# A change to a kernel

A Trainium2 kernel in Tile. Each change is traced through the code before it is run; then its result is given, and at the end why.

## The inputs

From the reference program:

~~~python
D_MODEL = 1024
BATCH = 1
SEQ = 512
DEPTH = 1
CHUNK = 64
D_MIX = D_MODEL
HEAD_DIM = 64
D_RWKV = D_MIX // 2
D_SB = D_MIX - D_RWKV
H_RWKV = D_RWKV // HEAD_DIM
H_SB = D_SB // HEAD_DIM
DECAY_LORA = 64
ICLR_LORA = 64
GATE_LORA = 128
VRES_LORA = 32
C_RWKV = 3 * D_RWKV + DECAY_LORA + ICLR_LORA + GATE_LORA
C_IN = C_RWKV + 3 * D_SB
SB_BLOCK = 128
N_EXPERTS = 32
TOP_K = 4
D_FF_EXPERT = D_MODEL
SWIGLU_ALPHA = 1.702
SWIGLU_LIMIT = 7.0
MOE_BLOCK = 128
NORM_EPS = 1e-6
GN_EPS = 1e-5 * HEAD_DIM
L2_EPS = 1e-12
CONV_WIDTH_A = D_MODEL // 2
CONV_K = 3
N_HEADS = 8
N_KV_GROUPS = 2
HEADS_PER_GROUP = N_HEADS // N_KV_GROUPS
ATTN_WIDTH = N_HEADS * HEAD_DIM
KV_WIDTH = N_KV_GROUPS * HEAD_DIM
CMP_BLOCK = 32
CMP_STRIDE = 16
SEL_BLOCK = 64
N_SEL = 16
WINDOW = 512
Q_BLOCK = 128
N_NSA_BRANCH = 3
ROPE_THETA = 10000.0
D_FF = 2816
N_MERGE = 2
EPS = 1e-6
NEG = -1e30
FORCE = 1e9
IN_COLS = sum(SPLIT_SIZES)
_drawn_inputs = setup_inputs
def setup_inputs(seed=0):
    out = dict(first_inputs(seed))
    for name, value in second_inputs(seed + 1).items():
        if name != "x":
            out[name + "_2"] = value
    return out
def setup_inputs(seed=0):
    import zlib
    import numpy as np
    out = dict(_drawn_inputs(seed))
    spreads = {}
    factors = {'norm1_g': 4.444,
     'decay_up': 2.854,
     'iclr_a0': 3.349,
     'k_k': 15.176,
     'lnx_w': 29.619,
     'lnx_b': 28.436,
     'q_norm_g': 6.024,
     'k_norm_g': 8.0,
     'sb_out_g': 18.217,
     'router_b': 15.018,
     'exp_b1': 8.0,
     'exp_b2': 25.41,
     'norm1_g_2': 3.165,
     'q_norm_g_2': 34.812,
     'k_norm_g_2': 34.208,
     'cmp_k_pe_2': 23.743,
     'cmp_v_pe_2': 33.072,
     'norm2_g_2': 15.36,
     'ffn_conv_b_2': 22.551,
     'norm2_g': 4.672}
    for name, (base, spread) in spreads.items():
        noise = np.random.default_rng([zlib.crc32(name.encode()), seed]).standard_normal(out[name].shape)
        drawn = base * np.exp(spread * noise) if base else spread * noise
        out[name] = jnp.asarray(drawn.astype(out[name].dtype))
    for name, factor in factors.items():
        out[name] = (out[name] * factor).astype(out[name].dtype)
    return out
~~~

## The kernel

This version passes the check below. Parts that the changes do not touch are left out, as marked.

~~~python
from contextlib import ExitStack
import concourse.bass as bass
import concourse.tile as tile
from concourse import mybir
from concourse._compat import with_exitstack
F32 = mybir.dt.float32
F32R = mybir.dt.float32r
BF = mybir.dt.bfloat16
I32 = mybir.dt.int32
U32 = mybir.dt.uint32
AF = mybir.ActivationFunctionType
OP = mybir.AluOpType
# ... lines 13 to 16 left out
D = 1024
NT = T // 128
KD = D // 128
CH = 64
NCH = T // CH
NE = 32
CAP = 96
# ... lines 24 to 57 left out
class Ker:
# ... lines 59 to 83 left out
    def mm(self, out, l, r, start=True, stop=True):
        self.nc.tensor.matmul(out, l, r, start=start, stop=stop, skip_group_check=True)
# ... lines 86 to 89 left out
    def split(self, h, l, src, eng=None):
        self.nc.scalar.copy(h, src)
# ... lines 92 to 246 left out
    def bcast_row(self, dst, ps, m, q, tag="bc", bufs=1):
        p = ps.tile([128, 512], F32, name=tag, tag=tag, bufs=bufs)
        self.mm(p, self.ones[32 * q:32 * q + 1, :], m[32 * q:32 * q + 1, :])
        self.nc.scalar.copy(dst, p)
    def phase_a(self):
        nc, a, tc, mm = self.nc, self.a, self.tc, self.mm
# ... lines 253 to 264 left out
        x = Q2.rearrange("p a b c d -> p (a b c d)").rearrange("p (i d) -> p i d", d=D)
        xn = Q1.rearrange("p a b c d -> p (a b c d)")[:, 0:NT * D].rearrange("p (i d) -> p i d", d=D)
        self.sel4 = self.cp.tile([4, 128], F32, name="sel4")
        nc.vector.tensor_copy(self.sel4.rearrange("p (q r) -> p q r", q=4),
                              self.ident[0:4, 0:4].unsqueeze(2).to_broadcast([4, 4, 32]))
# ... lines 270 to 292 left out
        rs = self.rstd_rows(pre, x, D, xn)
        for i in range(NT):
            nc.vector.tensor_scalar(xn[:, i, :], x[:, i, :], rs[:, i:i + 1], None, op0=OP.mult)
        for k in range(KD):
# ... lines 297 to 299 left out
            self.act(hH[:, k, :], t, AF.Identity, bias=sc[:, k:k + 1], scale=sc[:, 8 + k:9 + k])
# ... lines 301 to 354 left out
        for h in range(4):
            p = P("mm", 3)
            mm(p, iu[64:128, h * 128:(h + 1) * 128], lo[64:128, :])
            self.act(aT[:, h, :], p, AF.Sigmoid, bias=self.col("iclr_a0", h))
# ... lines 359 to 396 left out
        def headnorm(p, g, dst, pool, ps, tags=("hnq", "hnr", 1)):
# ... lines 398 to 402 left out
            self.act(r, p2, AF.Ln, bias=self.eps6, scale=1.0 / 64)
# ... lines 404 to 417 left out
        for h in range(4):
            vt = pp.tile([128, T], F32, name="vt", bufs=2)
            nc.scalar.copy(vt, proj(wchunk(2816 + 128 * h), 0))
# ... lines 421 to 447 left out
        def norm_heads(h, q):
# ... lines 449 to 461 left out
            self.act(r, p[:, :n], AF.Ln, bias=self.epsg, scale=1.0 / 64)
# ... lines 463 to 477 left out
        for c in range(NCH):
            PM = ch.tile([128, 8, 128], F32, name="PM", tag="PM", bufs=2)
            for s_ in range(2):
# ... lines 481 to 483 left out
                nc.vector.tensor_mul(pair(PM)[:, :, s_], p.rearrange("p (u t) -> p u t", t=128),
                                     self.pmask[:, None, :].to_broadcast([128, 4, 128]))
# ... lines 486 to 489 left out
            nc.scalar.copy(BK, p.rearrange("p (u t) -> p u t", t=64))
# ... lines 491 to 494 left out
            nc.scalar.copy(UV[64:128], p[64:128].rearrange("p (u t) -> p u t", t=64))
# ... lines 496 to 499 left out
            nc.scalar.copy(R, p[0:64].rearrange("p (u t) -> p u t", t=64))
# ... lines 501 to 511 left out
            if c + 1 < NCH:
# ... lines 513 to 522 left out
                nc.vector.tensor_mul(Sn, st.unsqueeze(2).to_broadcast([128, 4, 2, 64]),
                                     lm[:, :, c, :].unsqueeze(3).to_broadcast([128, 4, 2, 64]))
                Sc = ch.tile([128, 4, 64], F32, name="Sc", bufs=1)
                nc.gpsimd.tensor_mul(Sc, st, lam[:, :, c:c + 1].to_broadcast([128, 4, 64]))
# ... lines 527 to 533 left out
            nc.scalar.copy(YT[:, :, c * 64:(c + 1) * 64], p[:, 256:512].rearrange("p (h t) -> p h t", t=64))
# ... lines 535 to 547 left out
    def init_lists(self):
# ... lines 549 to 557 left out
        h2d = self.h2d = self.dr.tile([T + CAP, D], F32, name="h2d")
        acc = self.acc = self.dr.tile([T + CAP, D], F32, name="acc")
        for d, r0, r1 in ((h2d, T, T + CAP), (acc, 0, T + CAP)):
            nz = (r1 - r0) * D // (128 * 256)
            nc.sync.dma_start(d[r0:r1].rearrange("r d -> (r d)").rearrange("(p n c) -> p n c", p=128, c=256),
                                zf[:, None, :].to_broadcast([128, nz, 256]))
    def chunk_inverse(self, RE, Q1, Q2, ET, P):
        nc, mm, U = self.nc, self.mm, 64
# ... lines 566 to 589 left out
        for s in range(31):
# ... lines 591 to 593 left out
            nc.vector.tensor_mul(tv, E[:, 0:s + 1, s:s + 1].to_broadcast([128, s + 1, n]),
                                 XD[:, s:s + 1, s + 1:32].to_broadcast([128, s + 1, n]))
# ... lines 596 to 617 left out
    def sb_heads(self, ch, P, qT, kT, V, yH, yL, headnorm):
        nc, mm = self.nc, self.mm
        for h in range(4):
# ... lines 621 to 623 left out
            for i in reversed(range(NT)):
# ... lines 625 to 627 left out
                for s_ in range(2):
# ... lines 629 to 633 left out
                    self.act(e[:, :n], e[:, :n], AF.Ln, bias=1.0)
# ... lines 635 to 663 left out
    def phase_r(self, RY, yH, yL):
        nc, a, mm = self.nc, self.a, self.mm
# ... lines 666 to 670 left out
        x = self.x = lp.tile([128, NT, D], F32, name="x")
# ... lines 672 to 688 left out
        g1 = t_.tile([128, D], F32, name="g1")
        s2 = t_.tile([128, D], F32, name="s2")
        g2 = t_.tile([128, D], F32, name="g2")
        nc.gpsimd.dma_start(g2, a["norm2_g"].to_broadcast([128, D]))
# ... lines 693 to 695 left out
        nc.gpsimd.dma_start(rb, a["router_b"].to_broadcast([128, NE]))
# ... lines 697 to 727 left out
        for k in range(KD):
            mm(p[:, 0:NE], sc[:, 0, k:k + 1].to_broadcast([128, 128]), rw[:, k, :], k == 0, k == KD - 1)
        nc.vector.tensor_add(rb, p[:, 0:NE], rb)
        nc.vector.tensor_mul(rw, rw, sc[:, 1, :].unsqueeze(2).to_broadcast([128, KD, NE]))
# ... lines 732 to 738 left out
        def route(i, lg):
# ... lines 740 to 746 left out
            nc.vector.tensor_tensor(oh, ef.unsqueeze(2).to_broadcast([128, 4, NE]),
                                    io[:, None, :].to_broadcast([128, 4, NE]), op=OP.is_equal)
# ... lines 749 to 757 left out
            self.act(gt, V8[:, 0:4], AF.Exp, bias=gs[:, 0:1], accum_out=gs[:, 1:2])
# ... lines 759 to 762 left out
            nc.vector.tensor_mul(t1, oh, p[:, None, 0:NE].to_broadcast([128, 4, NE]))
# ... lines 764 to 766 left out
            nc.vector.tensor_tensor(A, ic[:, None, :].to_broadcast([128, 4, CAP]),
                                    pos.unsqueeze(2).to_broadcast([128, 4, CAP]), op=OP.is_equal)
            B = t_.tile([128, 4, 2 * NE], F32, name="B", bufs=RB1)
            nc.vector.tensor_sub(pos, tf[:, i, :], pos)
            nc.vector.tensor_mul(B[:, :, 0:NE], oh, pos.unsqueeze(2).to_broadcast([128, 4, NE]))
            nc.vector.tensor_mul(B[:, :, NE:], oh, tid[:, i, :, 1].bitcast(F32).unsqueeze(2).to_broadcast([128, 4, NE]))
# ... lines 773 to 783 left out
        for i in range(NT):
# ... lines 785 to 791 left out
            ht = t_.tile([128, D], F32, name="h2r", bufs=2)
# ... lines 793 to 797 left out
            rs = self.rstd_small(t_, ss[:, 0:1], 1.0 / D, [128, 1], log=True)
# ... lines 799 to 802 left out
            for b in range(2):
# ... lines 804 to 806 left out
                nc.scalar.copy(hT[:, 4 * b:4 * b + 4, :], p.rearrange("p (k t) -> p k t", t=128))
# ... lines 808 to 822 left out
    def overflow_blocks(self):
        nc = self.nc
        ES = ExitStack()
        t_ = self.pool(ES, "ovb", side="right")
        rows = self.tokl.rearrange("s e o -> (s e) o")
        done = []
        for i in range(NT):
            for j in range(4):
                st = nc.gpsimd.indirect_dma_start(
                    out=rows, out_offset=bass.IndirectOffsetOnAxis(ap=self.rowi[:, i, j:j + 1], axis=0),
                    in_=self.tid[:, i, j, :], in_offset=None)
                self.order(st, self.gathered)
                for d in done:
                    self.tc.declare_no_dep(st.ins, d.ins, reason="different rows")
                done.append(st)
        cnt = self.cnt
        nb = t_.tile([128, NE], F32, name="nb")
        nc.vector.tensor_scalar(nb, cnt, float(CAP), None, op0=OP.is_gt)
        for m in range(2, NPL // CAP):
            nc.vector.scalar_tensor_tensor(nb, cnt, float(m * CAP), nb, op0=OP.is_gt, op1=OP.add)
        cs = []
        for j in range(2):
            c_ = t_.tile([128, 16 + NE], F32, name=f"cs{j}")
            nc.vector.memset(c_[:, 0:16], 0.0)
            cs.append(c_)
        nc.vector.tensor_copy(cs[0][:, 16:], nb)
        for j, d in enumerate((1, 2, 4, 8, 16)):
            nc.vector.tensor_add(cs[1 - j % 2][:, 16:], cs[j % 2][:, 16:], cs[j % 2][:, 16 - d:16 + NE - d])
        incl = cs[1][:, 16:]
        ebm = t_.tile([128, NE], F32, name="ebm")
        nc.vector.tensor_scalar(ebm, incl, self.pio, None, op0=OP.is_le)
        eb = t_.tile([128, 2], F32, name="eb")
        nc.vector.reduce_sum(eb[:, 0:1], ebm, axis=AX)
        nc.vector.tensor_scalar(eb[:, 0:1], eb[:, 0:1], float(NE - 1), None, op0=OP.min)
        nc.vector.tensor_mul(ebm, ebm, nb)
        nc.vector.reduce_sum(eb[:, 1:2], ebm, axis=AX)
        nc.vector.tensor_sub(eb[:, 1:2], self.pio, eb[:, 1:2])
        nc.vector.tensor_scalar(eb[:, 1:2], eb[:, 1:2], 1.0, float(CAP), op0=OP.add, op1=OP.mult)
        nc.vector.tensor_scalar(eb[:, 1:2], eb[:, 1:2], float(NPL - CAP), None, op0=OP.min)
        ebi = t_.tile([128, 2], I32, name="ebi")
        nc.vector.tensor_copy(ebi, eb)
        ebd = self.dr.tile([128, 2], I32, name="ebd")
        nc.gpsimd.dma_start(ebd, ebi)
        nc.gpsimd.dma_start(self.ovr[:, 0:256], ebd.rearrange("p (o c) -> o (p c)", o=1))
        nc.vector.tensor_copy(self.novr, incl[0:1, NE - 1:NE])
        ES.close()
    def weights(self):
        L1 = lambda e: [(e, 1, hb, m, kh) for hb in range(2) for m in range(2) for kh in range(2)]
        L2 = lambda e: [(e, 2, kh, cb, 0) for kh in range(2) for cb in range(2)]
        seq = self.seq = []
        for e in range(NE):
            seq += L1(e) + (L2(e - 1) if e else [])
            if e == NE - 2:
                seq += L2(e)
        del seq[-4:]
        seq += L2(NE - 1)
        self.at_ = {c: n for n, c in enumerate(seq)}
        self.raw, self.hl = {}, {}
    def load(self, n):
        if n < len(self.seq):
            e, layer, u, v, kh = self.seq[n]
            if layer == 1:
                src = self.a["exp_w1"][0][e, 512 * kh:512 * kh + 512, 512 * u + D * v:512 * u + D * v + 512]
            else:
                src = self.a["exp_w2"][0][e, 512 * u:512 * u + 512, 512 * v:512 * v + 512]
            two = n % RAW >= self.nraw
            w = self.raw[n] = (self.wp2 if two else self.wp).tile([128, 4, 512], F32, name="wraw", tag="wraw",
                                                                  bufs=RAW - self.nraw if two else self.nraw)
            self.nc.sync.dma_start(w, src.rearrange("(k p) c -> p k c", p=128))
    def wcut(self, n, eng=None):
        self.hl[n] = self.wsplit(self.raw.pop(n), eng)
    def cut(self, n, eng=None):
        if n < len(self.seq):
            if n not in self.hl:
                self.wcut(n, eng)
                self.load(n + RAW)
    def phase_b(self):
        nc, a, mm = self.nc, self.a, self.mm
        C = CAP
        ES, PS = self.WB, ExitStack()
# ... lines 903 to 911 stand in the diff
        bp = self.pool(ES, "moe", side="right")
        psum = self.pool(PS, "psb", space=PSUM)
        P = lambda tag, bufs: psum.tile([128, 512], F32, name=tag, tag=tag, bufs=bufs)
        T_ = lambda tag, n=512: bp.tile([C, n], F32, name=tag, tag=tag, bufs=MB[tag])
        braw = {}
        def bias_load():
            for n, (src, c0, tag, w) in enumerate((("exp_b1", 0, "gl", 512), ("exp_b1", D, "gl", 512), ("exp_b1", 512, "ln", 512),
                                                   ("exp_b1", D + 512, "ln", 512), ("exp_b2", 0, "ys", 1024))):
                t = T_(tag, w)
                for h in range(2):
                    nc.sync.dma_start(t[32 * h:32 * h + 32], a[src][0, :, c0:c0 + w])
# ... lines 923 to 929 stand in the diff
                p = P("tr", 2)
                mm(p, self.ones[32 * j + 64:32 * j + 65, :], self.mod[2][32 * j + 64:32 * j + 65, :])
                nc.scalar.copy(g2[:, 512 * j:512 * j + 512], p[:C])
        self.table("silu_and_others")
        w1, w2 = a["exp_w1"][0], a["exp_w2"][0]
        def gather(e):
            xg = T_("xg", D)
            self.gathered = nc.gpsimd.indirect_dma_start(out=xg, out_offset=None, in_=self.h2d,
                                         in_offset=bass.IndirectOffsetOnAxis(ap=self.tli[:, e:e + 1], axis=0))
            return xg
        def turn(src, b, c0):
            p = P("tr", 2)
            for k in range(4):
                nc.tensor.transpose(p[:, k * C:(k + 1) * C], src[:, c0 + k * 128:c0 + (k + 1) * 128], self.ident[:C, :C])
            return p[:, 0:4 * C].rearrange("p (k c) -> p k c", c=C), slice(4 * b, 4 * b + 4)
        def parts(t, dst, scale=1.0):
            pv, ks = t
            self.act(dst[0][:, ks, :], pv, AF.Copy, scale=scale)
            nc.vector.scalar_tensor_tensor(dst[1][:, ks, :], pv, scale, dst[0][:, ks, :].bitcast(F32), op0=OP.mult, op1=OP.subtract)
        def pair(name):
            return [bp.tile([128, KD, C], F32R, name=f"{name}{j}", bufs=MB[name]) for j in range(2)]
        def swiglu(pg, pl):
            gl = T_("gl")
            nc.vector.tensor_scalar(gl, pg[:C], 7.0, None, op0=OP.min)
            self.act(gl, gl, AF.Silu, scale=1.702)
            ln = T_("ln")
            nc.vector.tensor_scalar(ln, pl[:C], 7.0, -7.0, op0=OP.min, op1=OP.max)
            self.last = nc.vector.scalar_tensor_tensor(ln, ln, 1.0, gl, op0=OP.add, op1=OP.mult)
            return ln
        seq, at_, hl, load, split = self.seq, self.at_, self.hl, self.load, self.cut
        ahead = self.nhl // self.parts - 1
        X = {}
        todo = {}
        def after(n, f):
            todo.setdefault(n, []).append(f)
        def keep(key, f):
            def g():
                X[key] = f()
            return g
        def plan(e):
            b, y0 = at_[(e, 1, 0, 0, 0)], at_[(e, 2, 0, 0, 0)]
            if e + 1 < NE:
                after(b, keep(("xg", e + 1), lambda: gather(e + 1)))
                n = b + XN if e == NE - 2 else b + 6
                for q in range(2):
                    after(n, keep(("tx", e + 1, q), lambda q=q: turn(X["xg", e + 1], q, 512 * q)))
                after(n + 1 if e == NE - 2 else max(min(at_[e + 1, 1, 0, 0, 0], b + 12) - ahead - 1, b + 7),
                      lambda: (X.__setitem__(("xt", e + 1), pair("at" if e == NE - 2 else "xt")),
                               [parts(X["tx", e + 1, q], X["xt", e + 1]) for q in range(2)]))
            steps = LS if e == NE - 1 else L30 if e == NE - 2 else (8, 11, 12, 13, 14)
            after(b + 4, keep(("ln", 0), lambda: swiglu(*X["hid", e, 0])))
            after(b + steps[0], keep(("ln", 1), lambda: swiglu(*X["hid", e, 1])))
            for q in range(2):
                after(b + steps[1 + 2 * q], keep(("t", q), lambda q=q: turn(X["ln", q], q, 0)))
                after(b + steps[2 + 2 * q], lambda q=q: (q or X.__setitem__(("at", e), pair("xt" if e >= NE - 2 else "at")),
                                                         parts(X["t", q], X["at", e], 1 / 1.702)))
            if e < NE - 1:
                after(y0 + (F30 if e == NE - 2 else 4), lambda: finish(e))
            else:
                after(y0 + OH, onehot)
                for cb in range(2):
                    after(y0 + LA + cb, lambda cb=cb: last(cb))
        def onehot():
            io, t = T_("gl"), bp.tile([C, 1], F32, name="tlc")
            nc.gpsimd.iota(io, pattern=[[1, T]], base=0, channel_multiplier=0, allow_small_or_imprecise_dtypes=True)
            nc.gpsimd.tensor_copy(t, self.tli[:, NE - 1:NE])
            X["one"] = self.wp.tile([C, T], F32R, name="one", tag="wraw", bufs=self.nraw)
            nc.gpsimd.tensor_scalar(X["one"], io, t, None, op0=OP.is_equal)
        def last(cb):
            if cb == 0:
                X["ys"] = self.wp.tile([C, 4, 512], F32R, name="ysp", tag="wraw", bufs=self.nraw)
            ys = T_("ln")
            weigh(ys, NE - 1, cb)
            self.split(X["ys"][:, cb], X["ys"][:, 2 + cb], ys)
        def weigh(ys, e, cb):
            nc.vector.scalar_tensor_tensor(ys, X["y", e][cb][:C], self.tlg[:, e:e + 1], g2[:, 512 * cb:512 * cb + 512],
                                           op0=OP.mult, op1=OP.mult)
        def finish(e):
            ys = T_("xg" if e == NE - 2 else "ys", D)
            for cb in range(2):
                weigh(ys[:, 512 * cb:512 * cb + 512], e, cb)
            self.add_rows(ys, self.tli[:, e:e + 1])
        def products(n):
            e, layer, u, v, kh = seq[n]
            if layer == 1:
                if u == 0 and v == 0 and kh == 0:
                    plan(e)
                if v == 0 and kh == 0:
                    X["hid", e, u] = [P("hid", 4), P("hid", 4)]
                p, xt, bias = X["hid", e, u][v], X["xt", e], b1s[:, D * v + 512 * u:D * v + 512 * u + 512]
            else:
                if u == 0 and v == 0:
                    X["y", e] = [P("hid", 4) if e >= NE - YH else P("y", 2) for _ in range(2)]
                p, xt, kh, bias = X["y", e][v], X["at", e], u, b2s[:, 512 * v:512 * v + 512]
            w = hl.pop(n)
            for k in range(4):
# ... lines 1026 to 1032 stand in the diff
                load(n)
            bias_load()
            for n in range(5):
                after(BS[n], lambda n=n: bias_split(n))
            after(BS[5], gate_rows)
            X["xg", 0], X["xt", 0] = gather(0), pair("xt")
            for n in range(ahead):
                split(n, nc.gpsimd)
            for q in range(2):
                parts(turn(X["xg", 0], q, 512 * q), X["xt", 0])
            for n in range(len(seq)):
                split(n + ahead)
                products(n)
                if n == SM:
                    for j in range(2):
                        nc.gpsimd.dma_start(self.x[:, 2 * j:2 * j + 2], self.acc[256 * j:256 * j + 256].rearrange("(i p) d -> p i d", p=128),
                                            accum_op=OP.add)
                if n == 30:
                    self.overflow_blocks()
                for f in todo.pop(n, ()):
                    f()
            for n in sorted(todo):
                for f in todo[n]:
                    f()
        self.whl = None
        ES.close()
        self.overflow(P)
        behind = nc.vector.tensor_copy(self.x[0:1, 0, 0:1], self.x[0:1, 0, 0:1])
        hp = self.pool(self.CR, "h2", side="right")
        h = [hp.tile([128, KD, T], F32R, name="hH2"), hp.tile([128, KD, T], F32R, name="hL2")]
        self.table("sqrt_and_others")
        if TS: self.order(self.tbl, self.sig)
        N = ExitStack()
        alt = []
        def Q():
            alt.append(0)
            return P(*TQ[len(alt) % len(TQ)])
        norm = self.norm_T(N, "norm1_g_2", Q, *h)
        if GO: self.order(self.gdma, behind)
        for cb in range(2):
            cs = slice(512 * cb, 512 * cb + 512)
            for i in range(NT):
                p = P("hid", 4)
                for j in range(2):
                    mm(p, X["one"][:, 128 * i:128 * i + 128], X["ys"][:, 2 * j + cb], j == 0, j == 1)
                self.behind = nc.vector.tensor_add(self.x[:, i, cs], p, self.x[:, i, cs])
                if cb:
                    norm.square(i, i - i % NG, NG)
                    if (i + 1) % NG == 0:
                        norm.rstd(i + 1 - NG, NG)
                        for i2 in range(i + 1 - NG, i + 1):
                            norm.turn(i2)
        N.close()
        PS.close()
        self.RB.close()
        return h
    def add_rows(self, ys, idx):
        self.nc.gpsimd.indirect_dma_start(out=self.acc, out_offset=bass.IndirectOffsetOnAxis(ap=idx, axis=0),
                                          in_=ys, in_offset=None, compute_op=OP.add)
    def overflow(self, P):
        nc, a, mm, tc = self.nc, self.a, self.mm, self.tc
        C = CAP
        ES = ExitStack()
        op_ = self.pool(ES, "ovp", side="left")
        self.order(nc.vector.tensor_copy(self.ovr[:, 256:257], self.novr), self.last)
        n = nc.values_load(self.ovr[0:1, 256:257], min_val=0, max_val=NOV)
        w1, w2 = a["exp_w1"][0], a["exp_w2"][0]
        with tc.For_i(0, n, 1) as b:
            e = nc.values_load(self.ovr[0:1, bass.ds(2 * b, 1)], min_val=0, max_val=NE - 1)
            at = nc.values_load(self.ovr[0:1, bass.ds(2 * b + 1, 1)], min_val=0, max_val=NPL - C)
            ix = op_.tile([C, 2], I32, name="ix")
            nc.sync.dma_start(ix, self.tokl[bass.ds(at, C), bass.ds(e, 1), :].rearrange("s e o -> s (e o)"))
            xg = op_.tile([C, D], F32, name="xg")
            nc.gpsimd.indirect_dma_start(out=xg, out_offset=None, in_=self.h2d,
                                         in_offset=bass.IndirectOffsetOnAxis(ap=ix[:, 0:1], axis=0))
            g2 = op_.tile([128, D], F32, name="g2o")
            for q in range(2):
                p = P("hid", 4)
                mm(p, self.ones[32 * q + 64:32 * q + 65, :], self.mod[2][32 * q + 64:32 * q + 65, :])
                nc.vector.tensor_copy(g2[:, 512 * q:512 * q + 512], p)
            one = op_.tile([C, T], F32, name="one")
            nc.gpsimd.iota(one, pattern=[[1, T]], base=0, channel_multiplier=0, allow_small_or_imprecise_dtypes=True)
            ixf = op_.tile([C, 1], F32, name="ixf")
            nc.vector.tensor_copy(ixf, ix[:, 0:1])
            nc.vector.tensor_scalar(one, one, ixf, None, op0=OP.is_equal)
            def trans(src, name):
                t = op_.tile([128, KD, C], F32, name=name)
                for k in range(KD):
                    p = P("tr", 2)
                    nc.tensor.transpose(p[:, :C], src[:, k * 128:(k + 1) * 128], self.ident[:C, :C])
                    nc.vector.tensor_copy(t[:, k, :], p[:, :C])
                return t
            b1, b2 = (a[n_][0][bass.ds(e, 1), :] for n_ in ("exp_b1", "exp_b2"))
            def gemm(xt, w, c0, bias):
                p = P("hid", 4)
                bb = op_.tile([1, 512], F32, name="bb", bufs=2)
                nc.sync.dma_start(bb, bias)
                mm(p[:C], self.ones[0:1, 0:C], bb, True, False)
                for k in range(KD):
                    wt = op_.tile([128, 512], F32, name="wt", bufs=4)
                    nc.sync.dma_start(wt, w[bass.ds(e, 1), 128 * k:128 * k + 128, c0:c0 + 512].rearrange("o p c -> (o p) c"))
                    mm(p[:C], xt[:, k, :], wt, False, k == KD - 1)
                return p
            xt = trans(xg, "xT")
            ac = op_.tile([C, D], F32, name="ac")
            for hb in range(2):
# ... lines 1139 to 1141 left out
                gl = op_.tile([C, 512], F32, name="gl")
                nc.vector.tensor_scalar(gl, pg[:C], 7.0, None, op0=OP.min)
                pl = gemm(xt, w1, D + c0, b1[:, D + c0:D + c0 + 512])
                nc.vector.tensor_scalar(av, pl[:C], 7.0, -7.0, op0=OP.min, op1=OP.max)
                nc.vector.scalar_tensor_tensor(av, av, 1.0, gl, op0=OP.add, op1=OP.mult)
                sg = op_.tile([C, 512], F32, name="sg")
# ... lines 1148 to 1150 left out
            ys = op_.tile([C, D], F32, name="xg")
            for cb in range(2):
                c0 = 512 * cb
                p = gemm(aT, w2, c0, b2[:, c0:c0 + 512])
                nc.vector.scalar_tensor_tensor(ys[:, c0:c0 + 512], p[:C], ix[:, 1:2].bitcast(F32), g2[:C, c0:c0 + 512],
# ... lines 1156 to 1161 left out
    def angles(self):
# ... lines 1163 to 1175 left out
        nc.vector.tensor_mul(ang, pf.unsqueeze(2).to_broadcast([128, NT, 32]), iv[:, None, :].to_broadcast([128, NT, 32]))
# ... lines 1177 to 1195 left out
    def norm_T(self, es, gain, P, dH, dL):
        nc = self.nc
        t_ = self.pool(es, "nT", side="right")
        g = t_.tile([128, D], F32, name="ng")
        self.gdma = nc.sync.dma_start(g, self.a[gain].to_broadcast([128, D]))
        S = {}
        def square(i, i0=None, n=1):
# ... lines 1203 to 1206 left out
            self.act(t_.tile([128, D], F32, name="nsq"), self.x[:, i, :], AF.Square, accum_out=S[i][0])
        def rstd(i, n=1):
            r = self.rstd_small(t_, S[i][1], 1.0 / D, [128, n], tag=f"{n}")
            for j in range(n):
                S[i + j] = r[:, j:j + 1]
        def turn(i):
            x, ts = self.x[:, i, :], slice(128 * i, 128 * i + 128)
            xn = t_.tile([128, D], F32, name="xn", bufs=2)
            nc.vector.scalar_tensor_tensor(xn, x, S[i], g, op0=OP.mult, op1=OP.mult)
            for b in range(2):
# ... lines 1217 to 1220 left out
                nc.scalar.copy(dH[:, ks, ts], pv)
# ... lines 1222 to 1228 left out
    def phase_c1(self, hH, hL):
        nc, a, mm = self.nc, self.a, self.mm
# ... lines 1231 to 1260 left out
        nc.gpsimd.dma_start(kg, a["k_norm_g_2"].to_broadcast([128, 3, 64]))
        qg = at.tile([128, 64], F32, name="qg")
        nc.gpsimd.dma_start(qg, a["q_norm_g_2"].to_broadcast([128, 64]))
# ... lines 1264 to 1287 left out
        for name, g in (("q", qg), ("s", kg[:, 1, :]), ("w", kg[:, 2, :])):
            rt[name] = ct.tile([128, 2, NT, 64], F32, name="rt" + name)
            nc.vector.tensor_mul(rt[name], self.cs, g[:, None, None, :].to_broadcast([128, 2, NT, 64]))
        def rope(src, nh, i, tab, dst):
# ... lines 1292 to 1297 left out
            nc.vector.tensor_mul(qn, src, r.unsqueeze(2).to_broadcast([128, nh, 64]))
            u = ct.tile([128, 8, 64], F32, name="ru", tag="ru", bufs=2)[:, 0:nh]
            nc.gpsimd.tensor_mul(u, qn, tab[:, 1, i:i + 1, :].to_broadcast([128, nh, 64]))
            nc.vector.tensor_mul(qn, qn, tab[:, 0, i:i + 1, :].to_broadcast([128, nh, 64]))
# ... lines 1302 to 1304 left out
        def use_q(i, p):
# ... lines 1306 to 1310 left out
            nc.scalar.copy(qT[:, :, 128 * i:128 * i + 128], t.rearrange("p (h t) -> p h t", t=128))
        def use_k(tab, kT_, V_, gates):
            def use(i, p):
                kr = ct.tile([128, 2, 64], F32, name="kr", bufs=2)
                rope(p[:, 0:128].rearrange("p (h d) -> p h d", d=64), 2, i, tab, kr.unsqueeze(2))
                nc.scalar.copy(V_[:, i, :], p[:, 128:256])
                if gates:
                    nc.scalar.copy(gn[:, i, :], p[:, 256:280])
                t = P("pt")
                nc.tensor.transpose(t[:, 0:128], kr.rearrange("p g d -> p (g d)"), self.ident)
                for g in range(2):
                    nc.scalar.copy(kT_[G[g], g, 128 * i:128 * i + 128], t[G[g], 0:128])
# ... lines 1323 to 1327 left out
        def conv(m, ct, bufs=2):
            p = projT(512 + 128 * m)
            ac = ct.tile([128, T], F32, name="ac", tag="rqn", bufs=bufs)
            nc.scalar.copy(ac, p)
# ... lines 1332 to 1343 left out
        def compress(br, c0):
# ... lines 1345 to 1354 left out
            nc.scalar.copy(raw, p.rearrange("p (i j) -> p i j", j=16))
# ... lines 1356 to 1370 left out
            self.act(hid, p[:, 0:31], AF.Silu, bias=pb)
            if br == "k":
# ... lines 1373 to 1383 left out
                nc.vector.tensor_mul(rows, rows, r.unsqueeze(2).to_broadcast([31, 2, 64]))
                nc.vector.tensor_mul(rows, rows, kg[0:31, 0:1, :].to_broadcast([31, 2, 64]))
# ... lines 1386 to 1417 left out
        def gate(n):
            p = projT(2840 + 1024 * (n % 2) + 128 * (n // 2))
            t = gp.tile([128, T], F32, name=f"gate{n}")
            nc.scalar.copy(t, p)
# ... lines 1422 to 1425 left out
        for i in range(NT):
# ... lines 1427 to 1436 left out
            for g in range(2):
                nc.vector.tensor_add(Sv[:, 4 * g:4 * g + 4], p[:, 0, 0:248].rearrange("p (h g k) -> p g h k", g=2, k=31)[:, g],
                                     cmn[:, i:i + 1, :].to_broadcast([128, 4, 31]))
            mx = at.tile([128, 8], F32, name="cmx", bufs=2)
            nc.vector.reduce_max(mx, Sv, axis=AX)
            nc.vector.tensor_sub(Sv, Sv, mx.unsqueeze(2).to_broadcast([128, 8, 31]))
# ... lines 1443 to 1446 left out
            nc.vector.tensor_mul(Sv, Sv, cm01[:, i:i + 1, :].to_broadcast([128, 8, 31]))
            nc.vector.tensor_mul(Sv, Sv, mx.unsqueeze(2).to_broadcast([128, 8, 31]))
# ... lines 1449 to 1451 left out
            nc.scalar.copy(ptc, t[:, 0:256].rearrange("p (g t) -> p g t", g=2))
            for hh in range(4):
                oc = slice(128 * hh, 128 * hh + 128)
                PTs = {}
                for b, kT_ in ((1, kTs), (2, kTw)):
# ... lines 1457 to 1459 left out
                    nc.vector.tensor_add(p[:, :, nk - 128:nk], p[:, :, nk - 128:nk], negq[:, None, :].to_broadcast([128, 2, 128]))
# ... lines 1461 to 1464 left out
                    for g in range(2):
                        self.act(E[:, g, 0:nk], p[:, g, 0:nk], AF.Exp, bias=st[:, 1, g:g + 1], accum_out=st[:, 2, g:g + 1])
# ... lines 1467 to 1482 left out
            nc.scalar.copy(ybH[:, :, qs], pv)
# ... lines 1484 to 1575 left out
                p = psum.tile([128, 512], F32, name="mm", tag="mm", bufs=2) if j == 0 else \
# ... lines 1577 to 1627 left out
~~~

## The check

Each version is built for the chip and then run in the instruction-level simulator with its race detector on. The run must end, and the outputs must be finite and agree with the reference within bounds. A version can fail by a data race, a semaphore race, a deadlock, NaN or inf, wrong values, a read of memory that it has not written, or a refusal by the build. The simulator fills memory that was never written with NaN and refuses most reads of bytes that still belong to an earlier tile. Tile gives a tile its slot at its first write; tiles of one tag take their slots in the order in which the code first writes them, while other ready work may be reordered; a deadlock over slots is found when the kernel is built. The race detector takes semaphore waits and drains, with what follows from them, as order. Queue order serves between TensorE's matmuls and transposes, except in the row-tile case below; on another engine it does not order a compute instruction's write after an earlier compute instruction's read, whatever the distance. It also counts as data races, when nothing orders them, two engines on one PSUM bank and 32-partition quadrant, reads included; two matmuls from different row tiles of one tiling mode into one bank and quadrant; and two Pool instructions in which different Q7 cores both read or both write the same 16 partitions, the cores being counted from each operand's start partition. A wait on an engine's compute instruction covers its earlier compute instructions. Most reads of SBUF or PSUM bytes last written under another tensor's name are refused, padding included.

## Change 1, to the kernel above

~~~diff
--- before.py
+++ after.py
@@ -903,9 +903,11 @@
         self.CR = ExitStack()
         self.wp2 = self.pool(ES, "wpb2", side="right")
         bb = self.pool(ES, "bias", side="right")
-        b1s = bb.tile([64, 2 * D], F32R, name="b1s")
-        b2s = bb.tile([64, D], F32R, name="b2s")
-        e2 = bb.tile([64, NE], F32R, name="e2")
+        b1s = bb.tile([128, 2 * D], F32R, name="b1s")
+        b2s = bb.tile([128, D], F32R, name="b2s")
+        e2 = bb.tile([128, NE], F32R, name="e2")
+        for t in (b1s, b2s, e2):
+            nc.gpsimd.memset(t[64:128].bitcast(F32), 0.0)
         for h in range(2):
             nc.vector.tensor_copy(e2[32 * h:32 * h + 32], self.ident[32 * h:32 * h + 32, 32 * h:32 * h + 32])
         g2 = bb.tile([C, D], F32, name="g2b")
@@ -923,7 +925,7 @@
                 braw[n] = t, (b1s if n < 4 else b2s)[:, c0:c0 + w]
         def bias_split(n):
             t, v = braw.pop(n)
-            nc.scalar.copy(v, t[0:64])
+            nc.scalar.copy(v[0:64], t[0:64])
             nc.vector.tensor_sub(v[32:64], t[32:64], v[32:64].bitcast(F32))
         def gate_rows():
             for j in range(2):
@@ -1026,7 +1028,7 @@
                 kk = 4 * kh + k
                 self.mm3(p[:C], (xt[0][:, kk, :], xt[1][:, kk, :]), w[k], kk == 0, False)
             if kh:
-                mm(p[:C], e2[:, e:e + 1].to_broadcast([64, C]), bias, False, True)
+                mm(p[:C], e2[:, e:e + 1].to_broadcast([128, C]), bias, False, True)
         ET_ = mybir.EngineType
         with self.tc.manual_schedule(engines={ET_.PE, ET_.Activation, ET_.DVE, ET_.SP}):
             for n in range(self.nraw, RAW):
~~~

### Trace

1. The hunks, in order.
   - Hunk 1: `b1s`, `b2s` and `e2` grow from 64 to 128 partitions. Three Pool memsets zero `t[64:128]` through a F32 bitcast.
   - Hunk 2: `bias_split` writes `v[0:64]` instead of `v`.
   - Hunk 3: the bias matmul's stationary operand becomes `[128, C]`, C = 96. The moving operand `bias` is a `[:, ...]` slice, so it widens to 128 partitions too. The output stays `p[:C]` in a `hid` or `y` bank.

2. Space. Per partition, `b1s` takes 2048·4 = 8192 bytes, `b2s` 4096 and `e2` 128. These free-dimension sizes are unchanged, and an allocation of fewer partitions already reserves its bytes on all 128. Nothing grows.

3. Operand shapes. `bias` is `b1s[:, D*v+512*u : ...+512]` for layer 1 and `b2s[:, 512*v : ...+512]` for layer 2, now [128, 512]. The lhsT is `e2[:, e:e + 1].to_broadcast([128, C])`. Both contract over 128 partitions from partition 0, and the output is 96 × 512 fp32, one 2 KiB bank. The shapes match.

4. Are all 128 rows written before the first read?
   - `e2` rows 0–31 and 32–63 come from the two `tensor_copy` calls of `ident` (32×32 blocks); rows 64–127 come from the memset, which covers all 32 columns.
   - `b1s` rows 64–127 are zeroed over 2048 columns and `b2s` over 1024.
   - Rows 0–63 come from `bias_split`: n = 0 writes columns 0–511, n = 1 writes 1024–1535, n = 2 writes 512–1023, n = 3 writes 1536–2047, and n = 4 writes all 1024 of `b2s`.
   No byte of a read operand stays unwritten. The `BS` values are left out, but the moments at which rows 0–63 are filled do not change.

5. Does `bias_split` still agree in shape? `v` is now `[128, w]`. `t` comes from `T_`, with C = 96 rows, of which 0–63 are loaded. `nc.scalar.copy(v[0:64], t[0:64])` is 64 against 64. The following subtraction uses `t[32:64]` and `v[32:64]`, all starting at partition 32. A bare `v` would have mismatched here; the diff cuts it.

6. Values. For expert e the product sums `e2[k, e] * bias[k, c]`. Rows 0–31 select the high part at k = e, rows 32–63 the low part at k = 32 + e, and rows 64–127 contribute 0·0. For e = 0 that is rows 0 and 32, for e = 15 rows 15 and 47, for e = 31 rows 31 and 63. The zeros are finite, so no NaN enters, and the sum equals the former one.

7. Flags and banks. The call keeps `False, True`, adding after the products begun with `kk == 0`. The Trainium skill's PSUM page says a matmul without `first_mm` adds where the bit is set; the first product set it on the same columns and quadrants. With K = 128 the bias matmul uses all four row groups instead of two, so it introduces no separate row tile into the bank.

8. Are the memsets ordered against their neighbours? On Pool the three write separate tiles, all on partitions 64–127, so the same cores 4–7 serve them, and on different bytes. The DVE copies of `e2` write partitions 0–63, the ACT copies of `b1s` also 0–63: no shared byte. The PE read overlaps the memset's bytes, and Tile tracks that read-after-write and emits the wait. `manual_schedule` lists PE, ACT, DVE and SP and is entered later; Pool is not in it.

9. Can an earlier first write tie up the slots? `b1s` and `b2s` now get their slots at the memset, before the `bias_split` copies. Each has its own tag in `bb`, and no other tile competes for those slots. A memset waits for whatever earlier tiles held the bytes; their users precede it in the code, so no wait runs back to it.

10. Legality of the memset. Pool writes SBUF, start partition 64 with 64 partitions, 4-byte elements: allowed. Is a F32 write into a F32R tile refused when a F32R matmul later reads it? The other printed writers, `nc.scalar.copy(v[0:64], ...)`, the `nc.vector.tensor_sub(v[32:64], ...)` and the `e2` copy, write as F32R; only this one goes through a bitcast. The Trainium skill does not say that a producer must write F32R. Zero is the same in both formats, so the value is safe; a builder check of the producer's dtype remains a risk.

11. Weighing. Races, unwritten rows, shapes and values close on steps 3 to 9. The riskiest new access is the matmul's read of rows 64–127, closed by `nc.gpsimd.memset(t[64:128].bitcast(F32), 0.0)`; the residue is the dtype of that write. The forecast is a pass.

Verdict before the run: it passes the check (chance of passing: 66 in 100).

### Result

The version passed the check.

## Why change 1 passed

A near version was refused by the build:

~~~text
AssertionError: tensor_copy partition size mismatch: AP[0] has 128 partitions, AP[1] has 64 partitions
  line 1600, in run: h = self.phase_b()
  line 1055, in phase_b: f()
  line 1038, in <lambda>: after(BS[n], lambda n=n: bias_split(n))
  line 928, in bias_split: nc.scalar.copy(v, t[0:64])
~~~

From that version to this one:

~~~diff
--- before.py
+++ after.py
@@ -926,5 +926,5 @@
         def bias_split(n):
             t, v = braw.pop(n)
-            nc.scalar.copy(v, t[0:64])
+            nc.scalar.copy(v[0:64], t[0:64])
             nc.vector.tensor_sub(v[32:64], t[32:64], v[32:64].bitcast(F32))
         def gate_rows():
~~~

The easiest place to break was `bias_split`. The change makes `b1s` and `b2s` 128 partitions tall, so the slice kept in `braw`, `(b1s if n < 4 else b2s)[:, c0:c0 + w]`, is 128 tall as well, while `t[0:64]` still has 64 rows. The version writes `nc.scalar.copy(v[0:64], t[0:64])`: 64 against 64.

The near version kept `nc.scalar.copy(v, t[0:64])`. The build refused it: "AP[0] has 128 partitions, AP[1] has 64 partitions". That is exactly the line in which the two versions differ. The deciding rule comes from the message: the two operands of this copy must have equal partition counts.

The other risk is that the bias matmul now contracts over 128 rows, of which `bias_split` and the `e2` copies fill only 0 to 63. The line `nc.gpsimd.memset(t[64:128].bitcast(F32), 0.0)` fills the rest of all three tiles, so rows 64 to 127 add 0·0 and no unwritten byte is read. What the check would report without the memset is not run; by the check's statement, unwritten memory holds NaN.

The matmul's shapes agree: `to_broadcast([128, C])` against a 128-row `bias`.

On a chip. No chip run of this version is shown, and a pass in the simulator leaves that open.

The trace in hindsight. The forecast was right. Steps 4 and 5 decided it, and the near version's run bears out the sentence "A bare `v` would have mismatched here".

Step 8 is false in "the same cores 4–7 serve them". The Q7 cores are counted from the operand's start partition, so 64 partitions starting at 64 fall to cores 0 to 3. Its conclusion stands: all three memsets start at partition 64, so in each the same core serves the same 16 partitions, and they write different tiles.

Step 10's open doubt is settled for build and simulator: a F32 bitcast memset into a F32R tile is accepted here. Step 9's "their users precede it in the code" rests on left-out lines; the pass shows only that this build found no slot cycle.

To carry over. When a tile is made taller in partitions, check every full slice of it, stored views included, against the partition count of its partner operand, and check that the added rows are written before a matmul contracts over them.
